# A change to a kernel

A Trainium2 kernel in raw Bass for eight cores. Each change is traced through the code before it is run; then its result is given, and at the end why.

## The inputs

From the reference program:

~~~python
D_MODEL = 1024
BATCH = 1
SEQ = 512
DEPTH = 2
CHUNK = 64
SC_WIDTH = D_MODEL // 2
SC_KERNEL = 3
GLA_HEADS = 4
GLA_DK = D_MODEL // 2 // GLA_HEADS
GLA_DV = D_MODEL // GLA_HEADS
GLA_RANK = 16
GLA_GATE_NORM = 16.0
CF_KERNEL = 31
MLP_HIDDEN = 4 * D_MODEL
EPS = 1e-6
GLA_KEY = GLA_HEADS * GLA_DK
GLA_VAL = GLA_HEADS * GLA_DV
AB_SPLIT = (SC_WIDTH, SC_WIDTH, SC_WIDTH, GLA_KEY, GLA_KEY, GLA_VAL, GLA_VAL, GLA_RANK)
AB_IN = sum(AB_SPLIT)
AB_MIX = SC_WIDTH + GLA_VAL
kernel_name = "hybrid_shortconv_gla_conformer_trunk"
_drawn_inputs = setup_inputs
def setup_inputs(seed: int = 0) -> dict:
    key = jax.random.key(seed)
    ks = iter(jax.random.split(key, 32))
    ne = (DEPTH + 1) // 2
    no = DEPTH // 2
    D = D_MODEL
    def nrm(shape, scale):
        return jax.random.normal(next(ks), shape, jnp.float32) * scale
    def gain(shape):
        return 1.0 + nrm(shape, 0.02)
    return {
        "x": nrm((BATCH, SEQ, D), 1.0),
        "norm_mix_pre": gain((DEPTH, D)),
        "norm_mix_post": gain((DEPTH, D)),
        "norm_mlp_pre": gain((DEPTH, D)),
        "norm_mlp_post": gain((DEPTH, D)),
        "ab_w_in": nrm((ne, D, AB_IN), D ** -0.5),
        "gla_w_gk2": nrm((ne, GLA_RANK, GLA_KEY), GLA_RANK ** -0.5),
        "gla_b_gk2": nrm((ne, GLA_KEY), 0.01),
        "sc_w_conv": nrm((ne, SC_KERNEL, SC_WIDTH), SC_KERNEL ** -0.5),
        "gla_norm_g": gain((ne, GLA_DV)),
        "ab_w_out": nrm((ne, AB_MIX, D), AB_MIX ** -0.5),
        "cf_w_pw1": nrm((no, D, 2 * D), D ** -0.5),
        "cf_b_pw1": nrm((no, 2 * D), 0.01),
        "cf_w_dw": nrm((no, CF_KERNEL, D), CF_KERNEL ** -0.5),
        "cf_b_dw": nrm((no, D), 0.01),
        "cf_ln_g": gain((no, D)),
        "cf_ln_b": nrm((no, D), 0.01),
        "cf_w_pw2": nrm((no, D, D), D ** -0.5),
        "cf_b_pw2": nrm((no, D), 0.01),
        "mlp_w1": nrm((DEPTH, D, MLP_HIDDEN), D ** -0.5),
        "mlp_w2": nrm((DEPTH, MLP_HIDDEN, D), MLP_HIDDEN ** -0.5),
    }
def setup_inputs(seed=0):
    import zlib
    import numpy as np
    out = dict(_drawn_inputs(seed))
    spreads = {}
    factors = {'norm_mix_post': 2.914,
     'norm_mlp_pre': 3.347,
     'norm_mlp_post': 10.866,
     'gla_b_gk2': 8.0,
     'gla_norm_g': 5.177,
     'cf_b_pw1': 8.0,
     'cf_b_dw': 5.486,
     'cf_ln_g': 24.762,
     'cf_ln_b': 49.831,
     'cf_b_pw2': 35.471}
    for name, (base, spread) in spreads.items():
        noise = np.random.default_rng([zlib.crc32(name.encode()), seed]).standard_normal(out[name].shape)
        drawn = base * np.exp(spread * noise) if base else spread * noise
        out[name] = __import__('jax').numpy.asarray(drawn.astype(out[name].dtype))
    for name, factor in factors.items():
        out[name] = (out[name] * factor).astype(out[name].dtype)
    return out
~~~

## The kernel

This version passes the check below. Parts that the changes do not touch are left out, as marked.

~~~python
from contextlib import ExitStack
import concourse.bass as bass
import numpy as np
from concourse import mybir
NCORES = 8
P = 128
D = 1024
SEQ = 512
KT = D // P
OWN = SEQ // NCORES
W = P
TILES = SEQ // P
WIN = TILES - 1
HEADS = 4
DK = D // 2 // HEADS
DV = D // HEADS
RANK = 16
QUAD = 32
RANK_ROWS = 2 * QUAD + RANK
KEY = HEADS * DK
SCW = D // 2
GATE_NORM = 16.0
CF_K = 31
HALO = CF_K - 1
CONV_IN = OWN + HALO
HID = 4 * D
HT = HID // P
EPS = 1e-6
LEVELS = 7
HALF = P // 2
CK = 4
CN = 512
CHUNK = CK * CN
STAGES = [("in_proj", 18), ("out_proj", 6), ("up0", 16), ("down0", 16), ("pw1", 8), ("pw2", 4), ("up1", 16), ("down1", 16)]
FIRST, _at = {}, 0
for _name, _n in STAGES:
    FIRST[_name] = _at
    _at += _n
CHUNKS = _at
RAW = 7
LATE_SLOTS = {20: RAW, 21: RAW + 1, 27: RAW + 2, FIRST["pw2"] + RAW + 3: RAW + 3, FIRST["pw2"] + RAW + 4: RAW + 4}
LATE_KB = (16, 24, 32, 44, 52)
SPLIT = 4
AHEAD = SPLIT - 1
def _slots():
    order, held, out = [(s, None) for s in range(RAW)], {}, []
    for i in range(CHUNKS):
        slot, before = (LATE_SLOTS[i], None) if i in LATE_SLOTS else order.pop(0)
        order.append((slot, i))
        held[slot] = held.get(slot, 0) + 1
        out.append((slot, held[slot], before))
    return out
SLOTS = _slots()
POOL_TAPS = 12
def pool_cols(i):
    if FIRST["pw2"] <= i < FIRST["pw2"] + 2:
        return 1792
    return 1024 if i < FIRST["up1"] else 896 if i < FIRST["down1"] else 768
GROUPS = ["k", "q", "sc_x", "sc_c", "sc_b", "v0", "v1", "gate0", "gate1"]
GROUP_COL = {"sc_x": 0, "sc_b": SCW, "sc_c": 2 * SCW, "q": 3 * SCW, "k": 3 * SCW + KEY,
             "v0": 3 * SCW + 2 * KEY, "v1": 3 * SCW + 2 * KEY + CN,
             "gate0": 3 * SCW + 2 * KEY + D, "gate1": 3 * SCW + 2 * KEY + D + CN}
LR_COL = 3 * SCW + 2 * KEY + 2 * D
GROUP_BANK = {"q": 7, "sc_x": 1, "sc_c": 2, "sc_b": 3, "v0": 0, "v1": 1, "gate0": 0, "gate1": 1}
VEC_SIZES = [("mix_pre", 2 * KT), ("mix_post", 2 * KT), ("mlp_pre", 2 * KT), ("mlp_post", 2 * KT),
# ... lines 66 to 71 left out
NVEC = _at
def build(nc, stream, x_t, x_tok, w_lr_in, w_gk2, b_gk2, vecs, squares, masks, halo_valid, b_pw2_rows, out_t):
    fp32, f32r, u8 = mybir.dt.float32, mybir.dt.float32r, mybir.dt.uint8
    ALU, ACT = mybir.AluOpType, mybir.ActivationFunctionType
    ctx = ExitStack()
    with ctx:
        def sb(name, shape, dt=fp32):
            return ctx.enter_context(nc.sbuf_tensor(name, shape, dt))
        def sem(name):
            return ctx.enter_context(nc.semaphore(name))
        raw, w_lo = [], []
        for i in range(RAW):
            with nc.sbuf_tensor(f"w_lo{i}", [P, CHUNK], f32r) as low_part:
                w_lo.append(low_part)
            raw.append(sb(f"raw{i}", [P, CHUNK]))
        w_hi = [sb(f"w_hi{i}", [P, CHUNK], f32r) for i in range(SPLIT)]
        x = sb("x", [P, KT, W])
        vec = sb("vec", [P, NVEC])
        sq_const = sb("sq_const", [P, 6 * P])
# ... lines 91 to 94 left out
        ss_o = sb("ss_o", [P, HEADS])
        ss_end = sb("ss_end", [P, 2])
        r_end = sb("r_end", [P, 1])
        arena_kb = 106
        def place(name, kb, shape, dt=fp32):
            with ExitStack() as below:
                if kb:
                    below.enter_context(nc.sbuf_tensor(name + "_below", [P, kb * 256], fp32))
                return below.enter_context(nc.sbuf_tensor(name, shape, dt))
        xk = place("xk", 0, [P, TILES - 1, D])
        xk_win = place("xk_win", 76, [P, D])
        hx_lo = place("hx_lo", 12, [P, TILES, KT, P], f32r)
        hx_hi = place("hx_hi", 28, [P, TILES, KT, P], f32r)
# ... lines 108 to 144 left out
        mix_lo = place("mix_lo", 6, [P, 12, P], f32r)
        mid_hi = place("mid_hi", 44, [P, HT, P], f32r)
        mid_lo = place("mid_lo", 60, [P, HT, P], f32r)
        mid_own = mid_lo
        y = place("y", 76, [P, D])
        sq = place("sq", 80, [P, KT, P])
        end_junk = place("end_junk", 84, [P, CN])
        b_rows = place("b_rows", 96, [P, D])
        z_tok = place("z_tok", 88, [P, 2, CN])
        z_sq = place("z_sq", 92, [P, 2, CN])
# ... lines 155 to 157 left out
        r_all = place("r_all", 10, [P, OWN])
        sel_r = place("sel_r", 86, [P, P])
        sq_sum = place("sq_sum", 87, [P, W])
        act_d = place("act_d", 11, [P, KT, OWN])
        a_hl = place("a_hl", 0, [P, KT, P], f32r)
        for i in range(len(LATE_SLOTS)):
            w_lo.append(place(f"w_lo{RAW + i}", LATE_KB[i], [P, CHUNK], f32r))
            raw.append(place(f"raw{RAW + i}", LATE_KB[i], [P, CHUNK]))
        prod = [place(f"prod{i}", 44 + 16 * i, [P, 2, CF_K * OWN]) for i in range(2)]
        prod_last = [place("prod_last_v", 76, [P, 2, (CF_K - POOL_TAPS) * OWN]), place("prod_last_p", 100, [P, 2, POOL_TAPS * OWN])]
        ctx.enter_context(nc.sbuf_tensor("arena", [P, arena_kb * 256], fp32))
        ps = ctx.enter_context(nc.psum_tensor("ps", [P, 8, 512], fp32))
# ... lines 170 to 172 left out
        after = sq_const[:, 3 * P:4 * P]
# ... lines 174 to 176 left out
        def vcol(name, c):
            return vec[:, VEC[name] + c:VEC[name] + c + 1]
        def vcols(name, c, n, m):
            return vec[:, VEC[name] + c:VEC[name] + c + n].rearrange("p (a i) -> p a i", i=1).broadcast_to([P, n, m])
        eps = vcol("eps", 0)
# ... lines 182 to 191 left out
        s_raw = [sem(f"s_raw{i}") for i in range(len(raw))]
# ... lines 193 to 196 left out
        s_used = sem("s_used")
# ... lines 198 to 265 left out
        s_h_hi = sem("s_h_hi")
        s_h_lo = sem("s_h_lo")
# ... lines 268 to 273 left out
        s_z_turned = sem("s_z_turned")
        s_own_relu = sem("s_own_relu")
        s_mid_hi = sem("s_mid_hi")
        s_own_square = sem("s_own_square")
        s_mid_lo = sem("s_mid_lo")
        s_pw1_out = sem("s_pw1_out")
        s_pw1_turned = sem("s_pw1_turned")
# ... lines 281 to 293 left out
        s_ln_bias = sem("s_ln_bias")
# ... lines 295 to 297 left out
        s_ln_rms = sem("s_ln_rms")
        s_ln_scaled = sem("s_ln_scaled")
        s_silu = sem("s_silu")
        s_a_hi = sem("s_a_hi")
        s_a_lo = sem("s_a_lo")
        block = ctx.enter_context(nc.Block())
        UP = (FIRST["up0"], FIRST["up1"])
        DOWN = (FIRST["down0"], FIRST["down1"])
        OUT, PW1, PW2 = FIRST["out_proj"], FIRST["pw1"], FIRST["pw2"]
        ENDS = [dict(last=(OUT + 3, OUT + 5), bank=(2, 3), gain=("mix_post", 0), pre=("mlp_pre", 0), bias=None, n=W),
# ... lines 308 to 310 left out
        def mlp_group(i, lag):
            for layer in range(2):
                g, odd = divmod(i - lag - UP[layer] - 1, 2)
                if not odd and 0 <= g < 8:
                    return layer, g
            return None
        def x_tokens(n):
            return x[:, :, W - n:]
        def squares_of(n):
            return flat(sq[:, :, :])[:, 0:KT * n].rearrange("p (a n) -> p a n", n=n)
        def products_of(g, t0, t1):
            buf, first = prod[g % 2], 0
            if g == 3:
                on_pool = t0 >= CF_K - POOL_TAPS
                buf, first = prod_last[on_pool], on_pool * (CF_K - POOL_TAPS)
            return buf[:, :, (t0 - first) * OWN:(t1 - first) * OWN]
# ... lines 327 to 339 left out
        VE_TAPS = CF_K - POOL_TAPS
        def tap_ranges(g):
            return ((0, VE_TAPS),) if g < 2 else ((0, VE_TAPS // 2), (VE_TAPS // 2, VE_TAPS))
        def parts_done(g):
            return sum(2 * len(tap_ranges(before)) for before in range(g))
        def at_level(lv):
            s = P >> lv
            return s, s // 2, halves(flat(b_t[:, :, :]), s)
        @block.sync
        def _(sp):
            def load(i):
                slot, _, before = SLOTS[i]
                if before is not None:
                    sp.wait_ge(s_used, before + 1)
                elif slot >= RAW + 3:
                    sp.wait_ge(s_tap_sums_ps, 2)
                    sp.wait_ge(s_tap_sums, 4)
                elif slot >= RAW:
                    sp.wait_ge(s_used, GROUPS.index("gate0") * 2)
                    if slot == RAW + 2:
                        sp.wait_ge(s_mix_lo, 5)
                sp.dma_start(raw[slot][:, :], stream[i]).then_inc(s_raw[slot], 16)
                if i == PW1 - RAW:
                    sp.wait_ge(s_b_rows_zero, 1)
                    sp.dma_start(b_rows[0:OWN, :], b_pw2_rows).then_inc(s_b_rows, 16)
            sp.dma_start(vec[:, :], vecs).then_inc(s_vec, 16)
            sp.dma_start(w_lr[:, :, :], w_lr_in).then_inc(s_lr_in, 16)
            for j in range(4):
                sp.dma_start(xt[:, :, 2 * j:2 * j + 2, :], x_t[:, :, 2 * j:2 * j + 2, :]).then_inc(s_xt[j], 16)
                if j == 0:
                    load(0)
            load(1)
            sp.dma_start(wgk2[:, :], w_gk2).then_inc(s_gk_in, 16)
            for t in range(TILES):
                sp.dma_start(xk[:, t, :] if t < WIN else xk_win[:, :], x_tok[t]).then_inc(s_xk[t], 16)
            sp.dma_start(b_gk[:, :], b_gk2).then_inc(s_bgk_in, 16)
            sp.dma_start(sq_const[:, :], squares).then_inc(s_const, 16)
            sp.dma_start(mask_in[:, :], masks).then_inc(s_mask, 16)
            sp.dma_start(valid[:, :], halo_valid).then_inc(s_mask, 16)
            for i in range(2, CHUNKS):
                load(i)
            for half in range(2):
                sp.wait_ge(s_x_new, 3 * KT + 4 * half + 4)
                sp.dma_start(out_t[:, 4 * half:4 * half + 4, :], x[:, 4 * half:4 * half + 4, W - OWN:]).then_inc(s_out, 16)
            sp.wait_ge(s_out, 32)
        @block.gpsimd
        def _(pool):
            X_COPY = GROUPS.index("sc_b") * 2 + 2
            nc.gpsimd.memset(scores[:, :, :], 0.0).then_inc(s_zeroed, 1)
            nc.gpsimd.memset(k_lv[:, :, :], 0.0).then_inc(s_zeroed, 1)
            for i in range(CHUNKS):
                if i == X_COPY:
                    for j in range(4):
                        pool.wait_ge(s_xt[j], 16)
                    nc.gpsimd.tensor_copy(x[:, :, :], xt[:, WIN, :, :]).then_inc(s_x_copied, 1)
                if i == 6:
                    pool.wait_ge(s_gates, 2)
                    nc.gpsimd.tensor_tensor(g_12[:, :], g_tok[:, 1, :], g_tok[:, 2, :], ALU.add).then_inc(s_g_12, 1)
                pool.wait_ge(s_hi, i + 1)
                s = i % SPLIT
                cols = slice(CHUNK - pool_cols(i), CHUNK)
                nc.gpsimd.tensor_tensor(w_lo[SLOTS[i][0]][:, cols], raw[SLOTS[i][0]][:, cols], w_hi[s][:, cols].bitcast(fp32),
                                        ALU.subtract).then_inc(s_lo_p, 1)
                if i == PW1 - 2 * RAW:
                    pool.wait_ge(s_mix_lo, 5)
                    nc.gpsimd.memset(b_rows[:, :], 0.0).then_inc(s_b_rows_zero, 1)
                for g in range(4):
                    if i == (PW1 + 7 if g else PW1 + 5):
                        pool.wait_ge(s_u_masked, g + 1)
                        if g == 2:
                            pool.wait_ge(s_tap_sums, 2)
                        for m in range(2):
                            tap_products(nc.gpsimd, g, m, CF_K - POOL_TAPS, CF_K).then_inc(s_prod_p, 1)
        @block.scalar
        def _(act):
            def split(i):
                if i >= CHUNKS:
                    return
                slot, times, _ = SLOTS[i]
                act.wait_ge(s_raw[slot], 16 * times)
                if i >= SPLIT:
                    act.wait_ge(s_used, i - SPLIT + 1)
                nc.scalar.activation(w_hi[i % SPLIT][:, :], raw[SLOTS[i][0]][:, :], ACT.Copy).then_inc(s_hi, 1)
            act.wait_ge(s_vec, 16)
            for kt in range(KT):
# ... lines 425 to 510 left out
            def softplus(i):
                if i == 1:
                    act.wait_ge(s_gk_abs, TILES)
                    nc.scalar.activation(softp[:, :, :], softp[:, :, :], ACT.Exp, scale=-1.0).then_inc(s_softplus, 1)
                if i == 2:
                    act.wait_ge(s_softplus, 1)
                    for half in range(2):
                        at = slice(2 * half, 2 * half + 2)
                        nc.scalar.activation(softp[:, at, :], softp[:, at, :], ACT.Ln, bias=1.0).then_inc(s_softplus, 1)
            def z_out(i):
                for g in range(4):
                    if i == PW1 + 2 * g + 2:
                        act.wait_ge(s_used, i)
                        act.wait_ge(s_h_rms, 2)
                        if g > 1:
                            act.wait_ge(s_pw1_turned, g - 1)
                        nc.scalar.activation(z_tok[:, g % 2, :], ps[:, (g + 2) % 4, :], ACT.Copy, scale=r_tok[:, :]).then_inc(s_pw1_out, 1)
            def end_sums(i):
                for n, e in enumerate(ENDS):
                    for half in range(2):
                        if i == e["last"][half] + (2, 1)[half]:
                            if e["n"] < W:
                                act.wait_ge(s_fold, 2 * (n - 2) + half + 1)
                                src = ps[:, 4 + half, :]
                            elif half == 0:
                                act.wait_ge(s_y, 2 * n + 1)
                                src = y[:, 0:CN]
                            else:
                                act.wait_ge(s_used, i)
                                src = ps[:, e["bank"][1], :]
                            if n or half:
                                act.wait_ge(s_y_squares, 2 * n + half)
                            nc.scalar.activation(end_junk[:, :], src, ACT.Square, accum_out=ss_end[:, half:half + 1]).then_inc(s_y_squares, 1)
                            act.wait_ge(s_y_squares, 2 * n + half + 1)
                            if half == 0:
                                nc.scalar.activation(ss_end[:, 0:1], ss_end[:, 0:1], ACT.Identity, bias=eps, scale=1.0 / D).then_inc(s_y_half_sum, 1)
                            else:
                                act.wait_ge(s_y_half_sum, n + 1)
                                nc.scalar.activation(r_end[:, :], ss_end[:, 1:2], ACT.Sqrt, bias=ss_end[:, 0:1], scale=1.0 / D).then_inc(s_y_root, 1)
                    if i == e["last"][1] + 3 and e["pre"]:
                        act.wait_ge(s_h_sum_ps, n + 1)
                        nc.scalar.activation(r_tok[:, :], ps[:, 5, 0:1], ACT.Sqrt, bias=eps, scale=1.0 / D).then_inc(s_h_root, 1)
            def end_x(i):
                for n, e in enumerate(ENDS):
                    if i == e["last"][1] + 1 and e["pre"]:
                        for m in range(KT):
                            act.wait_ge(s_x_new, KT * n + m + 1)
                            dst = hx_hi[:, WIN, m, 0:e["n"]]
                            nc.scalar.activation(dst, x_tokens(e["n"])[:, m, :], ACT.Copy, scale=vcol(e["pre"][0], e["pre"][1] + m)).then_inc(s_h_hi, 1)
                        src = x_tokens(e["n"]).rearrange("p a (r n) -> p a r n", r=1).broadcast_to([P, KT, W // e["n"], e["n"]])
                        dst = squares_of(W).rearrange("p a (r n) -> p a r n", n=e["n"])
                        nc.scalar.activation(dst, src, ACT.Square).then_inc(s_h_squares, 1)
            def mlp(i):
                at = mlp_group(i, 2)
                if at:
                    layer, g = at
                    if layer == 0:
                        act.wait_ge(s_z_turned, g + 1)
                        nc.scalar.activation(mid_hi[:, 4 * g:4 * g + 4, :], ps[:, 4 + g % 2, :].rearrange("p (a n) -> p a n", n=P),
                                             ACT.Copy).then_inc(s_mid_hi, 1)
                    else:
                        act.wait_ge(s_own_relu, g + 1)
                        nc.scalar.activation(mid_own[:, 4 * g:4 * g + 4, 0:OWN],
                                             z_sq[:, g % 2, 0:4 * OWN].rearrange("p (a n) -> p a n", n=OWN),
                                             ACT.Square).then_inc(s_mid_hi, 1)
            def conv_gates(i):
                for g in range(4):
                    if i == (PW1 + 2 * g + 3 if g < 3 else PW2):
                        act.wait_ge(s_pw1_turned, g + 1)
                        for m in range(2):
                            if g:
                                act.wait_ge(s_glu, 2 * (g - 1) + m + 1)
                            nc.scalar.activation(sg[:, m, :], ps[:, 4 + g % 2, (2 + m) * CONV_IN:(3 + m) * CONV_IN], ACT.Sigmoid,
                                                 bias=vcol("b_pw1", KT + 2 * g + m)).then_inc(s_glu_gate, 1)
            def conv(i):
                if i == PW2:
# ... lines 587 to 590 left out
                    act.wait_ge(s_var, 1)
                    nc.scalar.activation(r_all[:, 0:OWN], r_all[:, 0:OWN], ACT.Sqrt, bias=eps, scale=1.0 / D).then_inc(s_ln_root, 1)
                    for half in range(2):
                        at = slice(4 * half, 4 * half + 4)
                        act.wait_ge(s_ln_bias, half + 1)
                        nc.scalar.activation(act_d[:, at, :], act_d[:, at, :], ACT.Silu).then_inc(s_silu, 1)
                        act.wait_ge(s_silu, half + 1)
                        nc.scalar.activation(a_hl[:, at, 0:OWN], act_d[:, at, :], ACT.Copy).then_inc(s_a_hi, 1)
                    act.wait_ge(s_ln_bias, 2)
                    nc.scalar.activation(r_all[:, 0:1], r_all[:, 0:1], ACT.Sqrt)
            for i in range(CHUNKS + 2):
                mixer(i)
                end_sums(i)
# ... lines 604 to 611 left out
        @block.vector
        def _(dve):
            def split(i):
                if i >= CHUNKS:
                    return
                dve.wait_ge(s_hi, i + 1)
                s, cols = i % SPLIT, slice(0, CHUNK - pool_cols(i))
                nc.vector.tensor_tensor(w_lo[SLOTS[i][0]][:, cols], raw[SLOTS[i][0]][:, cols], w_hi[s][:, cols].bitcast(fp32),
                                        ALU.subtract).then_inc(s_lo_v, 1)
            dve.wait_ge(s_vec, 16)
            dve.wait_ge(s_lr_in, 16)
# ... lines 623 to 775 left out
            def end_copy(i):
                for n, e in enumerate(ENDS):
                    for half in range(2):
                        if i == e["last"][half] + 1:
                            dve.wait_ge(s_used, i)
                            if n and not half:
                                dve.wait_ge(s_y_turned, 2 * n)
                            src, at = ps[:, e["bank"][half], :], slice(half * CN, (half + 1) * CN)
                            if e["n"] == W and half:
                                dve.wait_ge(s_y_squares, 2 * n + 2)
                            if e["bias"]:
                                dve.wait_ge(s_b_rows, 16)
                                nc.vector.tensor_tensor(y[:, at], src, b_rows[:, at], ALU.add).then_inc(s_y, 1)
                            else:
                                nc.vector.tensor_copy(y[:, at], src).then_inc(s_y, 1)
                    if i == e["last"][1] + 1:
                        dve.wait_ge(s_y_root, n + 1)
                        nc.vector.reciprocal(r_end[:, :], r_end[:, :]).then_inc(s_y_rms, 1)
                        dve.wait_ge(s_y_rms, n + 1)
                        nc.vector.tensor_scalar(sel_r[:, 0:e["n"]], ident if e["n"] == W else fold, r_end[:, :], None, ALU.mult).then_inc(s_sel_r, 1)
                    if i == e["last"][1] + 2 and e["pre"]:
                        dve.wait_ge(s_h_squares, n + 1)
                        nc.vector.tensor_reduce(sq_sum[:, :], squares_of(W).rearrange("p a n -> p n a"),
                                                mybir.AxisListType.X, ALU.add).then_inc(s_x_squares_sum, 1)
                    if i == e["last"][1] + 3 and e["pre"]:
                        dve.wait_ge(s_h_root, n + 1)
                        nc.vector.reciprocal(r_tok[:, :], r_tok[:, :]).then_inc(s_h_rms, 1)
            def end_x(i):
                for n, e in enumerate(ENDS):
                    tok = e["n"]
                    if i == e["last"][1] + 1:
                        if n == 0:
                            dve.wait_ge(s_x_copied, 1)
                        def low(m):
                            gain = vcol(e["pre"][0], e["pre"][1] + m)
                            dve.wait_ge(s_h_hi, KT * n + m + 1)
                            dst = hx_lo[:, 0, m, :] if tok == W else hx_hi[:, WIN, m, OWN:]
                            nc.vector.scalar_tensor_tensor(dst, x_tokens(tok)[:, m, :], gain, hx_hi[:, WIN, m, 0:tok].bitcast(fp32),
                                                           ALU.mult, ALU.subtract).then_inc(s_h_lo, 1)
                        for m in range(KT):
                            dve.wait_ge(s_y_turned, 2 * n + m // 4 + 1)
                            nc.vector.scalar_tensor_tensor(x_tokens(tok)[:, m, :], ps[:, 6 + m // 4, m % 4 * tok:(m % 4 + 1) * tok],
                                                           vcol(e["gain"][0], e["gain"][1] + m), x_tokens(tok)[:, m, :],
                                                           ALU.mult, ALU.add).then_inc(s_x_new, 1)
                            if e["pre"] and m:
                                low(m - 1)
                        if e["pre"]:
                            low(KT - 1)
            def mid_low(i):
                at = mlp_group(i, 2)
                if at:
                    layer, g = at
                    n = 8 * layer + g
                    if layer == 0:
                        dve.wait_ge(s_mid_hi, n + 1)
                        nc.vector.tensor_tensor(mid_lo[:, 4 * g:4 * g + 4, :], ps[:, 4 + g % 2, :].rearrange("p (a n) -> p a n", n=P),
                                                mid_hi[:, 4 * g:4 * g + 4, :].bitcast(fp32), ALU.subtract).then_inc(s_mid_lo, 1)
                    else:
                        rl = z_sq[:, g % 2, 0:4 * OWN]
                        sq_z = z_sq[:, g % 2, 4 * OWN:8 * OWN]
                        dve.wait_ge(s_z_turned, n + 1)
                        nc.vector.tensor_scalar(rl, ps[:, 4 + g % 2, 0:4 * OWN], 0.0, None, ALU.max).then_inc(s_own_relu, 1)
                        dve.wait_ge(s_own_relu, g + 1)
                        nc.vector.tensor_tensor(sq_z, rl, rl, ALU.mult).then_inc(s_own_square, 1)
                        dve.wait_ge(s_own_square, g + 1)
                        dve.wait_ge(s_mid_hi, n + 1)
                        nc.vector.tensor_tensor(mid_own[:, 4 * g:4 * g + 4, OWN:], sq_z.rearrange("p (a n) -> p a n", n=OWN),
                                                mid_own[:, 4 * g:4 * g + 4, 0:OWN].bitcast(fp32), ALU.subtract).then_inc(s_mid_lo, 1)
            def z_out(i):
                at = mlp_group(i, 1)
                if at:
                    layer, g = at
                    n = 8 * layer + g
                    dve.wait_ge(s_used, i)
                    dve.wait_ge(s_h_rms, (1, 3)[layer])
                    if layer == 0:
                        nc.vector.tensor_scalar(z_tok[:, g % 2, :], ps[:, g % 4, :], r_tok[:, :], 0.0, ALU.mult, ALU.max).then_inc(s_z_relu, 1)
                        dve.wait_ge(s_z_relu, n + 1)
                        nc.vector.tensor_tensor(z_sq[:, g % 2, :], z_tok[:, g % 2, :], z_tok[:, g % 2, :], ALU.mult).then_inc(s_z_ready, 1)
                    else:
                        nc.vector.tensor_scalar(z_tok[:, g % 2, :], ps[:, g % 4, :], r_tok[:, :], None, ALU.mult).then_inc(s_z_ready, 1)
            def conv(i):
# ... lines 858 to 892 left out
                if i == PW2:
# ... lines 894 to 900 left out
                        nc.vector.scalar_tensor_tensor(d[:, at, :], mean, -1.0 / D, d[:, at, :], ALU.mult, ALU.add).then_inc(s_centred, 1)
                    dve.wait_ge(s_centred, 2)
                    nc.vector.tensor_tensor(act_d[:, :, :], d[:, :, :], vcols("ln_g", 0, KT, OWN), ALU.mult).then_inc(s_ln_gain, 1)
                    split(PW2)
                    dve.wait_ge(s_var_ps, 1)
                    nc.vector.tensor_reduce(r_all[:, 0:OWN], two(7), mybir.AxisListType.X, ALU.add).then_inc(s_var, 1)
                    dve.wait_ge(s_ln_root, 1)
                    nc.vector.reciprocal(r_all[:, 0:OWN], r_all[:, 0:OWN]).then_inc(s_ln_rms, 1)
                    dve.wait_ge(s_ln_rms, 1)
                    ra = r_all[:, 0:OWN].rearrange("p (a n) -> p a n", a=1).broadcast_to([P, 4, OWN])
                    for half in range(2):
                        at = slice(4 * half, 4 * half + 4)
                        dve.wait_ge(s_ln_gain, 1)
                        nc.vector.tensor_tensor(act_d[:, at, :], act_d[:, at, :], ra, ALU.mult).then_inc(s_ln_scaled, 1)
                        dve.wait_ge(s_ln_scaled, half + 1)
                        nc.vector.tensor_tensor(act_d[:, at, :], act_d[:, at, :], vcols("ln_b", 4 * half, 4, OWN), ALU.add).then_inc(s_ln_bias, 1)
                    for half in range(2):
                        at = slice(4 * half, 4 * half + 4)
                        dve.wait_ge(s_a_hi, half + 1)
                        nc.vector.tensor_tensor(a_hl[:, at, OWN:], act_d[:, at, :], a_hl[:, at, 0:OWN].bitcast(fp32), ALU.subtract).then_inc(s_a_lo, 1)
                    split(PW2 + 1)
                    split(PW2 + 2)
            for i in range(CHUNKS + 2):
                mixer(i)
                end_copy(i)
# ... lines 926 to 934 left out
        def _(pe):
            WARM_START, WARM_END, WARM_NORM = 8, 8, 6
            def keep_warm(n, bank, of=ident):
                for _ in range(n):
                    nc.tensor.matmul(ps[:, bank, 0:P], of, of, start=True, stop=True)
            def wait_chunk(i):
                pe.wait_ge(s_lo_v, i + 1)
                pe.wait_ge(s_lo_p, i + 1)
            def cols(i, a, part, c=0, n=CN):
                return (w_hi[i % SPLIT], w_lo[SLOTS[i][0]])[part][:, a * CN + c:a * CN + c + n]
            def product(out, hi, lo, i, a, start, stop, c=0, n=CN):
                nc.tensor.matmul(out, hi, cols(i, a, 0, c, n), start=start, stop=False)
                nc.tensor.matmul(out, lo, cols(i, a, 0, c, n), start=False, stop=False)
                return nc.tensor.matmul(out, hi, cols(i, a, 1, c, n), start=False, stop=stop)
            def product_own(out, hl, i, a, start, stop):
                nc.tensor.matmul(out, hl, cols(i, a, 0), start=start, stop=False)
                return nc.tensor.matmul(out, hl, cols(i, a, 1), start=False, stop=stop)
            h_hi = lambda kt: hx_hi[:, WIN, kt, :]
            h_lo = lambda kt: hx_lo[:, 0, kt, :]
            def mixer_before(i):
# ... lines 955 to 1072 left out
            def out_proj(i):
                half, k0 = ((0, 0), (1, 0), (0, 4), (0, 8), (1, 4), (1, 8))[i - OUT]
                if k0 == 0:
                    pe.wait_ge(s_mix_lo, 1)
                    pe.wait_ge(s_state, HEADS)
                else:
                    pe.wait_ge(s_mix_lo, 1 + 2 * (k0 // 4))
                for a in range(CK):
                    last = product(ps[:, 2 + half, :], mix_hi[:, k0 + a, :], mix_lo[:, k0 + a, :], i, a,
                                   start=k0 + a == 0, stop=k0 + a == 11)
                return last
            def from_h(i, bank, j, end_no, own):
                for a in range(CK):
                    kt = CK * j + a
                    pe.wait_ge(s_h_lo, KT * end_no + kt + 1)
                    if own:
                        last = product_own(ps[:, bank, :], hx_hi[:, WIN, kt, :], i, a, kt == 0, kt == KT - 1)
                    else:
                        last = product(ps[:, bank, :], h_hi(kt), h_lo(kt), i, a, kt == 0, kt == KT - 1)
                return last
            def up(layer, i):
                g, j = divmod(i - UP[layer], 2)
                if j == 0 and g >= 4:
                    pe.wait_ge(s_z_ready, 8 * layer + g - 3)
                return from_h(i, g % 4, j, 2 * layer, layer == 1)
            def down(layer, i):
                half, c = divmod(i - DOWN[layer], 8)
                if c == 0:
                    pe.wait_ge(s_z_ready, 8 * layer + 5 + half)
                pe.wait_ge(s_mid_lo, 8 * layer + c + 1)
                for a in range(CK):
                    kt = CK * c + a
                    if layer == 0:
                        last = product(ps[:, half, :], mid_hi[:, kt, :], mid_lo[:, kt, :], i, a, kt == 0, kt == HT - 1)
                    else:
                        last = product_own(ps[:, half, :], mid_own[:, kt, :], i, a, kt == 0, kt == HT - 1)
                return last
            def pw1(i):
                g, j = divmod(i - PW1, 2)
                return from_h(i, (g + 2) % 4, j, 1, False)
            def pw2(i):
                half, j = divmod(i - PW2, 2)
                pe.wait_ge(s_a_lo, j + 1)
                pe.wait_ge(s_pw1_out, 4)
                for a in range(CK):
                    kt = CK * j + a
                    last = product_own(ps[:, 2 + half, :], a_hl[:, kt, :], i, a, kt == 0, kt == KT - 1)
                return last
            def mlp_before(i):
                at = mlp_group(i, 2)
                if at:
                    layer, g = at
                    n = 8 * layer + g
                    pe.wait_ge(s_z_ready, n + 1)
                    if g > 1:
                        pe.wait_ge(s_mid_lo, n - 1)
                    for m in range(4):
                        if layer == 0:
                            last = nc.tensor.transpose(ps[:, 4 + g % 2, m * P:(m + 1) * P], z_sq[:, g % 2, m * P:(m + 1) * P], ident)
                        else:
                            last = nc.tensor.matmul(ps[:, 4 + g % 2, m * OWN:(m + 1) * OWN], z_tok[:, g % 2, m * P:(m + 1) * P], fold,
                                                    start=True, stop=True)
                    last.then_inc(s_z_turned, 1)
# ... lines 1136 to 1146 left out
                    def sums(bank, of, c0, c1):
                        for c in range(c0, c1, 2):
                            last = nc.tensor.matmul(ps[:, bank, 0:2 * OWN], ones, flat(of[:, c:c + 2, :]), start=c == 0, stop=c == KT - 2)
                        return last
# ... lines 1151 to 1199 left out
_INS = ["stream", "x_t", "x_tok", "w_lr_in", "w_gk2", "b_gk2", "vecs", "squares", "masks", "halo_valid", "b_pw2_rows"]
def _columns(a):
    return np.ascontiguousarray(a.reshape(-1, P).T)
def _shape_constants():
    j, i = np.arange(P)[:, None], np.arange(P)[None, :]
    squares = np.concatenate([np.ones((P, P)), np.eye(P), (j <= i) / GATE_NORM, (j > i) / GATE_NORM, np.ones((P, P)) / GATE_NORM,
                              np.tile(np.eye(OWN), (P // OWN, P // OWN))], axis=1).astype(np.float32)
    levels = []
    for lv in range(LEVELS):
        s = P >> lv
        n = np.arange(HALF)
        row = (n // (s // 2)) * s + s // 2 + n % (s // 2)
        levels.append((j // s == row // s) & (j % s < s // 2))
    return squares, np.concatenate([*levels, j == i], axis=1).astype(np.float32)
def _chunk(w, k0, c0, n=CN):
    return w[k0 * P:(k0 + CK) * P, c0:c0 + n].reshape(CK, P, n).transpose(1, 0, 2)
def _three(a, axis):
    gap = list(a.shape)
    gap[axis] = QUAD - RANK
    gap = np.zeros(gap, a.dtype)
    return np.concatenate([a, gap, a, gap, a], axis=axis)
# ... lines 1221 to 1225 left out
    def mlp(layer):
        up = [_chunk(a["mlp_w1"][layer], CK * j, CN * g) for g in range(8) for j in range(2)]
        return up + [_chunk(a["mlp_w2"][layer], CK * c, CN * half) for half in range(2) for c in range(8)]
# ... lines 1229 to 1236 left out
def kernel(**inputs):
# ... lines 1238 to 1244 left out
    cols = [_columns(p) for p in parts] + [np.full((P, 1), EPS, np.float32)]
# ... lines 1246 to 1260 left out
    args = [nc.dram_tensor(n, maps[0][n].shape, mybir.dt.from_np(maps[0][n].dtype), kind="ExternalInput").ap() for n in _INS]
    out_t = nc.dram_tensor("out_t", (P, KT, OWN), mybir.dt.float32, kind="ExternalOutput").ap()
# ... lines 1263 to 1267 left out
~~~

## The check

Each version is built for the chip and then run in the instruction-level simulator with its race detector on. The run must end, and the outputs must be finite and agree with the reference within bounds. A version can fail by a data race, a semaphore race, a deadlock, NaN or inf, wrong values, a read of memory that it has not written, or a refusal by the build. The simulator fills memory that was never written with NaN and refuses most reads of bytes that still belong to an earlier tile.

## Change 1, to the kernel above

~~~diff
--- before.py
+++ after.py
@@ -38,10 +38,13 @@
     _at += _n
 CHUNKS = _at
 RAW = 7
-LATE_SLOTS = {20: RAW, 21: RAW + 1, 27: RAW + 2, FIRST["pw2"] + RAW + 3: RAW + 3, FIRST["pw2"] + RAW + 4: RAW + 4}
-LATE_KB = (16, 24, 32, 44, 52)
 SPLIT = 4
 AHEAD = SPLIT - 1
+OWN_FROM = FIRST["pw2"]
+LATE_CHUNKS = [20, 21, 27] + [OWN_FROM + RAW + 3 + n for n in range(SPLIT + 3)] + [OWN_FROM + 21, OWN_FROM + 22]
+LATE_KB = [16, 24, 32] + [None] * SPLIT + [44, 52, 68, 0, 8]
+LATE_SLOTS = {chunk: RAW + n for n, chunk in enumerate(LATE_CHUNKS)}
+FROM_HI, FROM_TAPS, FROM_CONV = RAW + 3, RAW + 3 + SPLIT, RAW + 6 + SPLIT
 def _slots():
     order, held, out = [(s, None) for s in range(RAW)], {}, []
     for i in range(CHUNKS):
@@ -84,7 +87,11 @@
             with nc.sbuf_tensor(f"w_lo{i}", [P, CHUNK], f32r) as low_part:
                 w_lo.append(low_part)
             raw.append(sb(f"raw{i}", [P, CHUNK]))
-        w_hi = [sb(f"w_hi{i}", [P, CHUNK], f32r) for i in range(SPLIT)]
+        w_hi, raw_hi = [], []
+        for i in range(SPLIT):
+            with nc.sbuf_tensor(f"w_hi{i}", [P, CHUNK], f32r) as high_part:
+                w_hi.append(high_part)
+            raw_hi.append(sb(f"raw_hi{i}", [P, CHUNK]))
         x = sb("x", [P, KT, W])
         vec = sb("vec", [P, NVEC])
         sq_const = sb("sq_const", [P, 6 * P])
@@ -145,7 +152,8 @@
         mix_lo = place("mix_lo", 6, [P, 12, P], f32r)
         mid_hi = place("mid_hi", 44, [P, HT, P], f32r)
         mid_lo = place("mid_lo", 60, [P, HT, P], f32r)
-        mid_own = mid_lo
+        mid_own = place("mid_own", 60, [P, HT, OWN])
+        h_own = place("h_own", 40, [P, KT, OWN])
         y = place("y", 76, [P, D])
         sq = place("sq", 80, [P, KT, P])
         end_junk = place("end_junk", 84, [P, CN])
@@ -159,10 +167,13 @@
         sel_r = place("sel_r", 86, [P, P])
         sq_sum = place("sq_sum", 87, [P, W])
         act_d = place("act_d", 11, [P, KT, OWN])
-        a_hl = place("a_hl", 0, [P, KT, P], f32r)
-        for i in range(len(LATE_SLOTS)):
-            w_lo.append(place(f"w_lo{RAW + i}", LATE_KB[i], [P, CHUNK], f32r))
-            raw.append(place(f"raw{RAW + i}", LATE_KB[i], [P, CHUNK]))
+        for i, kb in enumerate(LATE_KB):
+            if kb is None:
+                raw.append(raw_hi[RAW + i - FROM_HI])
+                continue
+            if RAW + i < FROM_HI:
+                w_lo.append(place(f"w_lo{RAW + i}", kb, [P, CHUNK], f32r))
+            raw.append(place(f"raw{RAW + i}", kb, [P, CHUNK]))
         prod = [place(f"prod{i}", 44 + 16 * i, [P, 2, CF_K * OWN]) for i in range(2)]
         prod_last = [place("prod_last_v", 76, [P, 2, (CF_K - POOL_TAPS) * OWN]), place("prod_last_p", 100, [P, 2, POOL_TAPS * OWN])]
         ctx.enter_context(nc.sbuf_tensor("arena", [P, arena_kb * 256], fp32))
@@ -274,7 +285,6 @@
         s_z_turned = sem("s_z_turned")
         s_own_relu = sem("s_own_relu")
         s_mid_hi = sem("s_mid_hi")
-        s_own_square = sem("s_own_square")
         s_mid_lo = sem("s_mid_lo")
         s_pw1_out = sem("s_pw1_out")
         s_pw1_turned = sem("s_pw1_turned")
@@ -298,8 +308,6 @@
         s_ln_rms = sem("s_ln_rms")
         s_ln_scaled = sem("s_ln_scaled")
         s_silu = sem("s_silu")
-        s_a_hi = sem("s_a_hi")
-        s_a_lo = sem("s_a_lo")
         block = ctx.enter_context(nc.Block())
         UP = (FIRST["up0"], FIRST["up1"])
         DOWN = (FIRST["down0"], FIRST["down1"])
@@ -351,9 +359,13 @@
                 slot, _, before = SLOTS[i]
                 if before is not None:
                     sp.wait_ge(s_used, before + 1)
-                elif slot >= RAW + 3:
+                elif slot >= FROM_CONV:
+                    sp.wait_ge(s_used, OWN_FROM + 4)
+                elif slot >= FROM_TAPS:
                     sp.wait_ge(s_tap_sums_ps, 2)
                     sp.wait_ge(s_tap_sums, 4)
+                elif slot >= FROM_HI:
+                    sp.wait_ge(s_used, OWN_FROM)
                 elif slot >= RAW:
                     sp.wait_ge(s_used, GROUPS.index("gate0") * 2)
                     if slot == RAW + 2:
@@ -387,7 +399,7 @@
             X_COPY = GROUPS.index("sc_b") * 2 + 2
             nc.gpsimd.memset(scores[:, :, :], 0.0).then_inc(s_zeroed, 1)
             nc.gpsimd.memset(k_lv[:, :, :], 0.0).then_inc(s_zeroed, 1)
-            for i in range(CHUNKS):
+            for i in range(OWN_FROM):
                 if i == X_COPY:
                     for j in range(4):
                         pool.wait_ge(s_xt[j], 16)
@@ -413,7 +425,7 @@
         @block.scalar
         def _(act):
             def split(i):
-                if i >= CHUNKS:
+                if i >= OWN_FROM:
                     return
                 slot, times, _ = SLOTS[i]
                 act.wait_ge(s_raw[slot], 16 * times)
@@ -555,7 +567,7 @@
                     if i == e["last"][1] + 1 and e["pre"]:
                         for m in range(KT):
                             act.wait_ge(s_x_new, KT * n + m + 1)
-                            dst = hx_hi[:, WIN, m, 0:e["n"]]
+                            dst = hx_hi[:, WIN, m, :] if e["n"] == W else h_own[:, m, :]
                             nc.scalar.activation(dst, x_tokens(e["n"])[:, m, :], ACT.Copy, scale=vcol(e["pre"][0], e["pre"][1] + m)).then_inc(s_h_hi, 1)
                         src = x_tokens(e["n"]).rearrange("p a (r n) -> p a r n", r=1).broadcast_to([P, KT, W // e["n"], e["n"]])
                         dst = squares_of(W).rearrange("p a (r n) -> p a r n", n=e["n"])
@@ -570,7 +582,7 @@
                                              ACT.Copy).then_inc(s_mid_hi, 1)
                     else:
                         act.wait_ge(s_own_relu, g + 1)
-                        nc.scalar.activation(mid_own[:, 4 * g:4 * g + 4, 0:OWN],
+                        nc.scalar.activation(mid_own[:, 4 * g:4 * g + 4, :],
                                              z_sq[:, g % 2, 0:4 * OWN].rearrange("p (a n) -> p a n", n=OWN),
                                              ACT.Square).then_inc(s_mid_hi, 1)
             def conv_gates(i):
@@ -594,8 +606,6 @@
                         at = slice(4 * half, 4 * half + 4)
                         act.wait_ge(s_ln_bias, half + 1)
                         nc.scalar.activation(act_d[:, at, :], act_d[:, at, :], ACT.Silu).then_inc(s_silu, 1)
-                        act.wait_ge(s_silu, half + 1)
-                        nc.scalar.activation(a_hl[:, at, 0:OWN], act_d[:, at, :], ACT.Copy).then_inc(s_a_hi, 1)
                     act.wait_ge(s_ln_bias, 2)
                     nc.scalar.activation(r_all[:, 0:1], r_all[:, 0:1], ACT.Sqrt)
             for i in range(CHUNKS + 2):
@@ -612,7 +622,7 @@
         @block.vector
         def _(dve):
             def split(i):
-                if i >= CHUNKS:
+                if i >= OWN_FROM:
                     return
                 dve.wait_ge(s_hi, i + 1)
                 s, cols = i % SPLIT, slice(0, CHUNK - pool_cols(i))
@@ -809,17 +819,16 @@
                         def low(m):
                             gain = vcol(e["pre"][0], e["pre"][1] + m)
                             dve.wait_ge(s_h_hi, KT * n + m + 1)
-                            dst = hx_lo[:, 0, m, :] if tok == W else hx_hi[:, WIN, m, OWN:]
-                            nc.vector.scalar_tensor_tensor(dst, x_tokens(tok)[:, m, :], gain, hx_hi[:, WIN, m, 0:tok].bitcast(fp32),
+                            nc.vector.scalar_tensor_tensor(hx_lo[:, 0, m, :], x_tokens(tok)[:, m, :], gain, hx_hi[:, WIN, m, :].bitcast(fp32),
                                                            ALU.mult, ALU.subtract).then_inc(s_h_lo, 1)
                         for m in range(KT):
                             dve.wait_ge(s_y_turned, 2 * n + m // 4 + 1)
                             nc.vector.scalar_tensor_tensor(x_tokens(tok)[:, m, :], ps[:, 6 + m // 4, m % 4 * tok:(m % 4 + 1) * tok],
                                                            vcol(e["gain"][0], e["gain"][1] + m), x_tokens(tok)[:, m, :],
                                                            ALU.mult, ALU.add).then_inc(s_x_new, 1)
-                            if e["pre"] and m:
+                            if e["pre"] and tok == W and m:
                                 low(m - 1)
-                        if e["pre"]:
+                        if e["pre"] and tok == W:
                             low(KT - 1)
             def mid_low(i):
                 at = mlp_group(i, 2)
@@ -831,16 +840,10 @@
                         nc.vector.tensor_tensor(mid_lo[:, 4 * g:4 * g + 4, :], ps[:, 4 + g % 2, :].rearrange("p (a n) -> p a n", n=P),
                                                 mid_hi[:, 4 * g:4 * g + 4, :].bitcast(fp32), ALU.subtract).then_inc(s_mid_lo, 1)
                     else:
-                        rl = z_sq[:, g % 2, 0:4 * OWN]
-                        sq_z = z_sq[:, g % 2, 4 * OWN:8 * OWN]
                         dve.wait_ge(s_z_turned, n + 1)
-                        nc.vector.tensor_scalar(rl, ps[:, 4 + g % 2, 0:4 * OWN], 0.0, None, ALU.max).then_inc(s_own_relu, 1)
-                        dve.wait_ge(s_own_relu, g + 1)
-                        nc.vector.tensor_tensor(sq_z, rl, rl, ALU.mult).then_inc(s_own_square, 1)
-                        dve.wait_ge(s_own_square, g + 1)
-                        dve.wait_ge(s_mid_hi, n + 1)
-                        nc.vector.tensor_tensor(mid_own[:, 4 * g:4 * g + 4, OWN:], sq_z.rearrange("p (a n) -> p a n", n=OWN),
-                                                mid_own[:, 4 * g:4 * g + 4, 0:OWN].bitcast(fp32), ALU.subtract).then_inc(s_mid_lo, 1)
+                        if g > 1:
+                            dve.wait_ge(s_mid_hi, n - 1)
+                        nc.vector.tensor_scalar(z_sq[:, g % 2, 0:4 * OWN], ps[:, 4 + g % 2, 0:4 * OWN], 0.0, None, ALU.max).then_inc(s_own_relu, 1)
             def z_out(i):
                 at = mlp_group(i, 1)
                 if at:
@@ -901,7 +904,6 @@
                         nc.vector.scalar_tensor_tensor(d[:, at, :], mean, -1.0 / D, d[:, at, :], ALU.mult, ALU.add).then_inc(s_centred, 1)
                     dve.wait_ge(s_centred, 2)
                     nc.vector.tensor_tensor(act_d[:, :, :], d[:, :, :], vcols("ln_g", 0, KT, OWN), ALU.mult).then_inc(s_ln_gain, 1)
-                    split(PW2)
                     dve.wait_ge(s_var_ps, 1)
                     nc.vector.tensor_reduce(r_all[:, 0:OWN], two(7), mybir.AxisListType.X, ALU.add).then_inc(s_var, 1)
                     dve.wait_ge(s_ln_root, 1)
@@ -914,12 +916,6 @@
                         nc.vector.tensor_tensor(act_d[:, at, :], act_d[:, at, :], ra, ALU.mult).then_inc(s_ln_scaled, 1)
                         dve.wait_ge(s_ln_scaled, half + 1)
                         nc.vector.tensor_tensor(act_d[:, at, :], act_d[:, at, :], vcols("ln_b", 4 * half, 4, OWN), ALU.add).then_inc(s_ln_bias, 1)
-                    for half in range(2):
-                        at = slice(4 * half, 4 * half + 4)
-                        dve.wait_ge(s_a_hi, half + 1)
-                        nc.vector.tensor_tensor(a_hl[:, at, OWN:], act_d[:, at, :], a_hl[:, at, 0:OWN].bitcast(fp32), ALU.subtract).then_inc(s_a_lo, 1)
-                    split(PW2 + 1)
-                    split(PW2 + 2)
             for i in range(CHUNKS + 2):
                 mixer(i)
                 end_copy(i)
@@ -938,6 +934,10 @@
                 for _ in range(n):
                     nc.tensor.matmul(ps[:, bank, 0:P], of, of, start=True, stop=True)
             def wait_chunk(i):
+                if i >= OWN_FROM:
+                    slot, times, _ = SLOTS[i]
+                    pe.wait_ge(s_raw[slot], 16 * times)
+                    return
                 pe.wait_ge(s_lo_v, i + 1)
                 pe.wait_ge(s_lo_p, i + 1)
             def cols(i, a, part, c=0, n=CN):
@@ -946,9 +946,9 @@
                 nc.tensor.matmul(out, hi, cols(i, a, 0, c, n), start=start, stop=False)
                 nc.tensor.matmul(out, lo, cols(i, a, 0, c, n), start=False, stop=False)
                 return nc.tensor.matmul(out, hi, cols(i, a, 1, c, n), start=False, stop=stop)
-            def product_own(out, hl, i, a, start, stop):
-                nc.tensor.matmul(out, hl, cols(i, a, 0), start=start, stop=False)
-                return nc.tensor.matmul(out, hl, cols(i, a, 1), start=False, stop=stop)
+            def product_own(bank, of, i, a, kt, n):
+                at = slice(OWN * (kt % 2), OWN * (kt % 2) + OWN)
+                return nc.tensor.matmul(ps[at, bank, :], of, raw[SLOTS[i][0]][:, a * CN:(a + 1) * CN], start=kt < 2, stop=kt >= n - 2)
             h_hi = lambda kt: hx_hi[:, WIN, kt, :]
             h_lo = lambda kt: hx_lo[:, 0, kt, :]
             def mixer_before(i):
@@ -1084,10 +1084,11 @@
             def from_h(i, bank, j, end_no, own):
                 for a in range(CK):
                     kt = CK * j + a
-                    pe.wait_ge(s_h_lo, KT * end_no + kt + 1)
                     if own:
-                        last = product_own(ps[:, bank, :], hx_hi[:, WIN, kt, :], i, a, kt == 0, kt == KT - 1)
+                        pe.wait_ge(s_h_hi, KT * end_no + kt + 1)
+                        last = product_own(bank, h_own[:, kt, :], i, a, kt, KT)
                     else:
+                        pe.wait_ge(s_h_lo, KT * end_no + kt + 1)
                         last = product(ps[:, bank, :], h_hi(kt), h_lo(kt), i, a, kt == 0, kt == KT - 1)
                 return last
             def up(layer, i):
@@ -1099,24 +1100,24 @@
                 half, c = divmod(i - DOWN[layer], 8)
                 if c == 0:
                     pe.wait_ge(s_z_ready, 8 * layer + 5 + half)
-                pe.wait_ge(s_mid_lo, 8 * layer + c + 1)
+                pe.wait_ge((s_mid_lo, s_mid_hi)[layer], 8 * layer + c + 1)
                 for a in range(CK):
                     kt = CK * c + a
                     if layer == 0:
                         last = product(ps[:, half, :], mid_hi[:, kt, :], mid_lo[:, kt, :], i, a, kt == 0, kt == HT - 1)
                     else:
-                        last = product_own(ps[:, half, :], mid_own[:, kt, :], i, a, kt == 0, kt == HT - 1)
+                        last = product_own(half, mid_own[:, kt, :], i, a, kt, HT)
                 return last
             def pw1(i):
                 g, j = divmod(i - PW1, 2)
                 return from_h(i, (g + 2) % 4, j, 1, False)
             def pw2(i):
                 half, j = divmod(i - PW2, 2)
-                pe.wait_ge(s_a_lo, j + 1)
+                pe.wait_ge(s_silu, j + 1)
                 pe.wait_ge(s_pw1_out, 4)
                 for a in range(CK):
                     kt = CK * j + a
-                    last = product_own(ps[:, 2 + half, :], a_hl[:, kt, :], i, a, kt == 0, kt == KT - 1)
+                    last = product_own(2 + half, act_d[:, kt, :], i, a, kt, KT)
                 return last
             def mlp_before(i):
                 at = mlp_group(i, 2)
@@ -1125,7 +1126,7 @@
                     n = 8 * layer + g
                     pe.wait_ge(s_z_ready, n + 1)
                     if g > 1:
-                        pe.wait_ge(s_mid_lo, n - 1)
+                        pe.wait_ge(*((s_own_relu, g - 1) if layer else (s_mid_lo, n - 1)))
                     for m in range(4):
                         if layer == 0:
                             last = nc.tensor.transpose(ps[:, 4 + g % 2, m * P:(m + 1) * P], z_sq[:, g % 2, m * P:(m + 1) * P], ident)
~~~

### Trace

1. The diff, hunk by hunk.
 - Constants: `OWN_FROM`, twelve `LATE_CHUNKS`, twelve `LATE_KB`, and three slot thresholds.
 - Allocation: `raw_hi[0..3]` overlays `w_hi`. `mid_own` becomes fp32 at 60 KB and `h_own` is new at 40 KB. `a_hl` goes. Late slots are added.
 - Semaphores `s_own_square`, `s_a_hi` and `s_a_lo` are removed.
 - `load`: three wait branches replace one.
 - Pool, ACT and DVE splits stop at `OWN_FROM`.
 - ACT: `end_x` writes `h_own`, `mlp` writes all of `mid_own`, and `conv` loses the `a_hl` copy.
 - DVE: `low` runs only for `tok == W`, the layer-1 `mid_low` is shortened, and `conv` loses its low parts and splits.
 - PE: `wait_chunk` waits on `s_raw` from `OWN_FROM`. `product_own` is one fp32 matmul into 64 partitions. The waits in `from_h`, `down`, `pw2` and `mlp_before` move.

2. Slots. The stages start at 0, 18, 24, 40, 56, 64, 68 and 84, with 100 chunks, so `OWN_FROM` = 64. Late chunks 20, 21, 27 take slots 7–9; 74–77 take 10–13; 78–80 take 14–16; 85 and 86 take 17 and 18. The thresholds 10, 14 and 17 agree. `raw_hi[RAW + i - FROM_HI]` at i=3 is index 0. In `_slots`, chunk 7 has before=0, chunk 28 has 18, chunk 73 has 63, chunk 81 has 64, chunk 87 has 68 and chunk 99 has 80. `w_lo` now has 10 entries. Splits stop at chunk 63, whose slot is at most 9, so no index runs out.

3. Can `sp` hang? Chunk 73 waits `s_used` 64, chunk 74 waits 64, chunk 81 waits 65, chunk 84 waits 68, and chunks 85 and 86 wait 68. Each awaited chunk was loaded earlier. Pool's tap products sit at i=61 and i=63, inside `range(64)`. No cycle shows.

4. Is `raw_hi` free at chunk 74? `w_hi` was last written for chunks 60–63. PE used those after `s_lo_v` and `s_lo_p`, so the Pool and DVE reads of `w_hi` precede `s_used` 64. The branch `sp.wait_ge(s_used, OWN_FROM)` closes it.

5. Is the new product legal and right? `ps[at, bank, :]` is partitions 0–63 for even kt and 64–127 for odd kt, with stationary [128, 64] and moving [128, 512], all fp32. One output fills one bank. The Trainium skill's PSUM page states that the bits `first_mm` clears cover a bank by the quadrants written, and that groups in different quadrants are independent. Thus kt=1 with `start=kt < 2` does not clear kt=0's partial sum. For KT=8 the stops are kt 6 and 7; for HT=32 they are 30 and 31. `fold` is a tiled identity and adds partitions j and j+64, so even and odd halves sum. Bias rows 64–127 are zero. The values agree.

6. `h_own` spans 40–42 KB, over `hx_hi[:, WIN]` (28+12=40). ACT writes it after `s_x_new` 17, which follows pw2 and therefore all pw1 reads. PE waits `s_h_hi` 16+kt+1, and ACT adds eight for n=2. Slot 9 ends at 40 KB. Nothing collides.

7. `mid_own` is 32·64·4 = 8192 bytes, 60–68 KB. Slots 14 and 15 cover 44–60, slot 16 covers 68–76. Slot 16 overlays the end of `prod[1]` (60–75.5), released by `s_tap_sums` 4 and `s_tap_sums_ps` 2. The lines that raise those are left out; Pool's wait for 2 before group 2 reuses `prod[0]` is consistent with two per group, which would put group 1 within 4. It stays unproven, but gives no visible fault.

8. Layer-1 MLP. g=0: PE transposes after `s_z_ready` 9, DVE writes `z_sq[0]`, ACT squares after `s_own_relu` 1 into kt 0–3. g=2: DVE waits `s_mid_hi` 9, which is group 0's square, so `z_sq[0]` is free; PE waits `s_own_relu` 1, so bank 4 has been read. g=7: DVE waits `s_mid_hi` 14, which is group 5. `down` waits `s_mid_hi` 8+c+1, up to 16. The removed `s_own_square` had no other printed reader. These orderings hold.

9. The removed blocks in `conv`: pw2 now reads `act_d` after `s_silu` j+1, and ACT raises that per half after the in-place Silu. The halves match kt 0–3 and 4–7. The dropped `s_h_lo` for n=2 has no printed waiter left, since pw1's `end_no` is 1.

10. Slots 17 and 18 are wholly new memory for loads: 0–8 KB and 8–16 KB. Tenants of 8–16 KB include `r_all` (10–10.25 KB), `act_d` (11–13 KB) and `hx_lo[:, 0]` (12–16 KB). Are all of them finished when `sp.wait_ge(s_used, OWN_FROM + 4)` passes at 68? `act_d`: PE reads it in chunks 64–67, so yes. `hx_lo`: read by pw1, yes. `r_all` as DVE's multiplier: before `s_ln_bias` 2, hence before Silu and `s_silu` 2, yes.

11. One `r_all` access remains. After the loop over halves ACT runs `act.wait_ge(s_ln_bias, 2)` and then `nc.scalar.activation(r_all[:, 0:1], r_all[:, 0:1], ACT.Sqrt)`. It has no `then_inc`. It comes after the second Silu in ACT's queue. PE's chunks 65 and 67 wait `s_silu` 2, which the Silu raises before this Sqrt is finished or even begun. So `s_used` 68 proves the Silu done, not the Sqrt.

12. Could a later ACT increment reach PE before chunk 67 finishes? ACT's next steps after conv(64) in printed code are `end_sums` at i=67 (taking pw2's ends as 65 and 67), which raises `s_y_squares` and `s_y_half_sum`, `end_sums` at 68, which raises `s_y_squares` and `s_y_root`, and `end_x` at 68, which raises `s_h_hi` and `s_h_squares`. Printed DVE uses of the first come at i=68, and PE's use of `s_h_hi` is chunk 68. `s_pw1_out` 4 and group 3's gate feed conv's own inputs, so they precede it. `end_before` and some of `conv_before` are left out; the full pw2 normalisation needs both halves, thus chunk 67 itself, and an earlier wait there on half 0's sums alone stays a doubt.

13. Could `sp` be held some other way? Its largest `s_used` wait up to chunk 86 is 68; the others are `s_tap_sums`, `s_tap_sums_ps`, `s_mix_lo` and `s_b_rows_zero`, all earlier than the Silu. Chunk 87 waits 69, one load too late. So the DMA of chunk 86 writes bytes 8–16 KB with nothing ordering it after the ACT read and write of the first column at 10 KB. Before the change nothing was loaded there: late slots began at 16 KB. In time the Sqrt runs far ahead, so the values would probably be right; the missing edge is the fault.

14. Weighing. The slot arithmetic, the PSUM halves and the layer-1 chain close. The unordered pair, `r_all[:, 0:1]` by ACT against `raw[18]` by DMA, is present on every schedule as a missing edge, whatever the timing. The remaining doubt is an unseen PE wait, or a detector that only sees real overlap. The forecast is a data race reported at the load of chunk 86.

Verdict before the run: it fails with a data race (chance of passing: 30 in 100).

### Result

The version failed with a data race.

~~~text
RaceCondition: Single-core race (core 0)
WRITE(raw18) without proper synchronization with prior op WRITE(r_all) which is Activation instruction #185, but this WRITE is only synchronized with Activation instructions through #184. The current op is SDMA packets on HWDGE queue of SP (qSPDynamicHW) engines 0,1,2,3,4,5,6,7,8,9,10,11,12,13,14,15 (#102 on engine 0).
Prior Instruction I-864 : ACT Activation wait:S[s_ln_bias]>=2 out=[dt.float32@r_all_set:[[64, 128], [1, 1]]] in=[dt.float32@r_all_set:[[64, 128], [1, 1]], 0, 1, 0] func=ActivationFunctionType.Sqrt 
Current Instruction I-239 :  SP DMACopy wait:S[s_used]>=68 out=[dt.float32@raw18_set:[[2048, 128], [1, 2048]]] in=[dt.float32@stream_set+22544384:[[2048, 128], [1, 2048]]] queue=qSPDynamicHW mode=Copy oob_is_err=True cce_op=AluOpType.bypass single_packet=False ant_dge_precooked=True  update:S[s_raw18]+=16
~~~

## Trying a fix

Steps 11 and 13 found this fault: instruction #185 is the `ACT.Sqrt` on `r_all[:, 0:1]`, `raw18` is chunk 86's load, and `S[s_ln_bias]>=2` and `S[s_used]>=68` are the two waits. A repair must count the Sqrt and hold that load for it.

~~~diff
--- before.py
+++ after.py
@@ -362,4 +362,5 @@
                 elif slot >= FROM_CONV:
                     sp.wait_ge(s_used, OWN_FROM + 4)
+                    sp.wait_ge(s_silu, 3)
                 elif slot >= FROM_TAPS:
                     sp.wait_ge(s_tap_sums_ps, 2)
@@ -608,5 +609,5 @@
                         nc.scalar.activation(act_d[:, at, :], act_d[:, at, :], ACT.Silu).then_inc(s_silu, 1)
                     act.wait_ge(s_ln_bias, 2)
-                    nc.scalar.activation(r_all[:, 0:1], r_all[:, 0:1], ACT.Sqrt)
+                    nc.scalar.activation(r_all[:, 0:1], r_all[:, 0:1], ACT.Sqrt).then_inc(s_silu, 1)
             for i in range(CHUNKS + 2):
                 mixer(i)
~~~

The Sqrt raises `s_silu` to 3 after the two Silus in ACT's order, so PE's waits for 1 and 2 keep their meaning, and `raw18` is written only after it. No deadlock shows: conv needs only chunks loaded before 85. The remaining risk is a second fault after chunk 86, in the fp32 layer-1 MLP or in a left-out line; the printed chain closes, so a pass is the likelier outcome. Chance of passing: 82 in 100.

The patched version passed the check.

The run confirms that counting the Sqrt and waiting for `s_silu` 3 removes the race; the patched version was not run on a chip. The patch cures the fault but orders more than needed: chunk 85, at 0 to 8 KB, also waits, though the Sqrt touches none of its bytes. "A repair must count the Sqrt" is too strong: a Sqrt that reads bytes nothing writes later and writes a column of its own, outside the bytes of every load, would serve as well. Moving the output alone would not, since the read of `r_all[:, 0:1]` would still be unordered before the load.

## Why change 1 failed

The rule: a load must be ordered after every earlier read or write of its bytes, and not only after the instruction in front of such an access on its queue. The message reports the earlier write. Before the change these lines were protected by placement, since the late slots began at 16 KB.

On a chip a late Sqrt would damage one column of chunk 86. It has most of pw2 and the DMA latency to finish, so harm is possible but not shown (not run).

The trace in hindsight. The forecast was right, and by the right cause: steps 11 and 13 named both accesses, and step 14 the load. A false detail: step 12 says "Printed DVE uses of the first come at i=68". The printed DVE wait on `s_y_squares` needs `e["n"] == W and half`, and the narrow ends start at n=2, so none comes there; at i=68 DVE waits `s_y_root`. The conclusion stands.

Step 10 is too broad in calling 0 to 16 KB new to loads, and step 13 in saying so of 8 to 16 KB: `xk`, 12 KB placed at 0 KB, is filled by DMA from `x_tok` at the start, so its part of those bytes is new only to chunk loads. Step 12 took the ends 65 and 67 from left-out lines, and step 7 left the tap sums unproven. The message settles step 12's doubt and step 14's about a detector that sees only real overlap; the run of the patched version shows no race at slot 16.

To carry over. When a load is placed over old scratch memory, list every access to those bytes, including one whose result nobody reads, and check that the awaited count follows that instruction itself, not the one before it on its queue.
